# A change to a kernel

A Trainium2 kernel in raw Bass. Each change is traced through the code before it is run; then its result is given, and at the end why.

## The inputs

From the reference program:

~~~python
D_MODEL = 1024
BATCH = 1
SEQ = 256
DEPTH = 2
N_A_LAYERS = DEPTH // 2
N_B_LAYERS = DEPTH - N_A_LAYERS
MIX_W = D_MODEL
MEM_LEN = 256
MEM_HEADS = 4
MEM_HEAD_DIM = 64
MEM_W = MEM_HEADS * MEM_HEAD_DIM
SEQ_MIX_W = MIX_W - MEM_W
HGRN_EXPAND = 128
HGRN_HEADS = SEQ_MIX_W // HGRN_EXPAND
HGRN_DK = HGRN_EXPAND
HGRN_DV = SEQ_MIX_W // HGRN_HEADS
HGRN_CHUNK = 64
SB_HEAD_DIM = 64
SB_HEADS = SEQ_MIX_W // SB_HEAD_DIM
SB_BLOCK = 128
A_IN_W = 4 * SEQ_MIX_W + MEM_W
B_IN_W = SEQ_MIX_W + MEM_W
N_GROUPS = 4
EXPERTS_PER_GROUP = 4
N_EXPERTS = N_GROUPS * EXPERTS_PER_GROUP
TOP_K_IN_GROUP = 2
D_EXPERT = 256
DEEPNORM_ALPHA = (2 * DEPTH) ** 0.25
DEEPNORM_BETA = (8 * DEPTH) ** -0.25
LN_EPS = 1e-5
RMS_EPS = 1e-6
DEPTH_2 = 1
N_MIXERS = 2
N_ATTN_LAYERS = (DEPTH_2 + N_MIXERS - 1) // N_MIXERS
N_SSM_LAYERS = DEPTH_2 // N_MIXERS
ATTN_HEAD_DIM = 64
ATTN_HEADS = D_MODEL // ATTN_HEAD_DIM
Q_BLOCK = 128
SSM_EXPAND = 2
SSM_D_INNER = SSM_EXPAND * D_MODEL
SSM_HEAD_DIM = 64
def setup_inputs(seed=0):
    out = dict(first_inputs(seed))
    for name, value in second_inputs(seed + 1).items():
        if name != "x":
            out[name + "_2"] = value
    return out
def setup_inputs(seed=0):
    import zlib
    import numpy as np
    out = dict(_drawn_inputs(seed))
    spreads = {}
    factors = {'mem': 3.185,
     'a_gnorm': 8.0,
     'w_mem_kv': 3.141,
     'b_group': 8.0,
     'b_router': 8.0,
     'ln_mix_b_2': 2.844,
     'ffn_conv_b_2': 8.0,
     'ln_ffn_b_2': 2.956,
     'ple_b_gate_2': 24.108}
    for name, (base, spread) in spreads.items():
        noise = np.random.default_rng([zlib.crc32(name.encode()), seed]).standard_normal(out[name].shape)
        drawn = base * np.exp(spread * noise) if base else spread * noise
        out[name] = __import__('jax').numpy.asarray(drawn.astype(out[name].dtype))
    for name, factor in factors.items():
        out[name] = (out[name] * factor).astype(out[name].dtype)
    return out
~~~

## The kernel

This version passes the check below. Parts that the changes do not touch are left out, as marked.

~~~python
import math
from contextlib import ExitStack
import concourse.bass as bass
from concourse import mybir
F32 = mybir.dt.float32
F32R = mybir.dt.float32r
I32 = mybir.dt.int32
I8 = mybir.dt.int8
ALU = mybir.AluOpType
ACT = mybir.ActivationFunctionType
AX = mybir.AxisListType.X
P = 128
D = 1024
T = 256
TB = T // P
KC = D // P
# ... lines 17 to 27 left out
FFN = 2816
FC = FFN // P
ALPHA = 4 ** 0.25
ALPHA_2 = 2 ** 0.25
# ... lines 32 to 36 left out
HALF = 2048
RING = 4
# ... lines 39 to 41 left out
_sizes = [("A_Q", 3), ("A_F", 3), ("A_IG", 6), ("A_QM", 1), ("MK0", 1), ("MV0", 1),
          ("MV1", 1), ("O0", 4), ("MK1", 1), ("E0", 0), ("B_V", 3), ("B_KQ", 7),
          ("O1", 4), ("E1", 0),
          ("C_V", 4), ("C_QK", 8), ("O2", 4), ("PP", 1), ("UP", 22), ("DN", 11), ("PG", 4)]
AT = {}
_at = 0
for _name, _k in _sizes:
    AT[_name] = _at
# ... lines 50 to 89 left out
SETS = {"x": 0, "mem": 2, "O0": 4, "L1": 6, "L3": 10, "p": 14, "L4": 15, "L5": 19}
# ... lines 91 to 127 left out
    last = {}
# ... lines 129 to 134 left out
        self.eng, self.sem, self.n, self.dyn = eng, sem, 0, None
# ... lines 136 to 150 left out
def build(nc, a, out, FAST_LIMIT=SLOTS):
    ctx = ExitStack()
    with ctx:
# ... lines 154 to 160 left out
        def sem(name):
            if name not in sems:
                sems[name] = ctx.enter_context(nc.semaphore(name))
            return sems[name]
        raw = sb("raw", [P, RING, HALF])
        w_hi = sb("w_hi", [P, RING, HALF], F32R)
        w_lo = sb("w_lo", [P, RING, HALF], F32R)
        x_res = sb("x_res", [P, TB, D])
        xt = sb("xt", [P, 2, KC, T], F32R)
        xt_hi, xt_lo = xt[:, 0, :, :], xt[:, 1, :, :]
        mixed = sb("mixed", [P, TB, D])
        gain = sb("gain", [P, 2, D])
        mt_hi = sb("mt_hi", [P, KC, T], F32R)
        mt_lo = sb("mt_lo", [P, KC, T], F32R)
# ... lines 175 to 185 left out
        before = sb("before", [P, P])
# ... lines 187 to 195 left out
        r_w = sb("r_w", [P, 2, KC, 20])
        ln_fm = sb("ln_fm", [P, 2, 2, KC])
# ... lines 198 to 200 left out
        f_w = sb("f_w", [P, KC, 2, 16], F32R)
# ... lines 202 to 205 left out
        conv = sb("conv", [P, 4, FC])
# ... lines 207 to 216 left out
        hi_as_raw = over("hi_as_raw", "w_hi", [P, RING, HALF])
        lo_as_raw = over("lo_as_raw", "w_lo", [P, RING, HALF])
        x_slots = [over("x_slots0", "mt_hi", [P, KC, T]), over("x_slots1", "mt_lo", [P, KC, T])]
# ... lines 220 to 234 left out
        r_beta = ar(8192, 2, KC, 20)
        r_part = ar(8512, 2, 4, 20)
        x_hi, x_lo = (t[:].rearrange("p (b k) t -> p b (k t)", b=TB) for t in (xt_hi, xt_lo))
        xt_raw = ar(0, KC, T)
# ... lines 239 to 249 left out
        lo_split = sem("lo_split")
        half_used = sem("half_used")
# ... lines 252 to 256 left out
        def w_half(h, part):
            return part[:, h % RING, :]
# ... lines 259 to 270 left out
        def _(sp):
# ... lines 272 to 290 left out
            def put(make):
                nonlocal h
                if h >= RING:
                    sp.wait_ge(lo_split, h - RING + 1)
# ... lines 295 to 298 left out
            def experts(layer):
# ... lines 300 to 303 left out
                for n, (kind, e, half) in enumerate(STREAM):
# ... lines 305 to 309 left out
                    elif s < RING:
                        sp.wait_ge(lo_split, base - RING + s + 1)
                    else:
                        sp.wait_ge(half_used, base - RING + (s - RING) // 2 + 1)
                    r, landed = slab(layer, n), slab_sem(layer, n)
                    if kind == "G":
                        for i in range(2):
                            cs = slice(HALF // 2 * i, HALF // 2 * i + HALF // 2)
# ... lines 318 to 330 left out
            for c in range(2):
                cs = slice(512 * c, 512 * c + 512)
# ... lines 333 to 387 left out
            for j in range(FC // 2):
                put(fm(wu2, FFN + 256 * j))
                put(fm(wu2, 256 * j))
            for j in range(FC // 2):
# ... lines 392 to 398 left out
            for n, (b, at, width) in enumerate(GATE_TILES):
                sp.wait_ge(sem("result"), n + 1)
                cs = slice(at, at + width)
# ... lines 402 to 415 left out
        def _(pool):
# ... lines 417 to 462 left out
            whole_w = small_w[:, 0:2, :].rearrange("p l (k e) -> p l k e", k=KC)
            for o, part in ((r_w[:], 0), (r_beta, 1)):
                scale = ln_fm[:, :, part, :].rearrange("p l (k o) -> p l k o", o=1).to_broadcast([P, 2, KC, 20])
# ... lines 466 to 477 left out
            for b in range(3):
                n += 1
                power(n, slice(4 * b, 4 * b + 4))
            for turn in range(6):
                for b in range(TB):
                    n += 1
                    power(n, slice(b, b + 1))
# ... lines 485 to 509 left out
        ff_a = ar(2048, FC, T)
# ... lines 511 to 545 left out
        def ff_banks(j, q):
            at = 4 * ((j + 1) % 2) + 2 * q
            return psum[:, at:at + 2, :]
# ... lines 549 to 552 left out
        def small_parts(part):
            return [(f_w[:, :, part, :], small_w[:, 2, 0:128].rearrange("p (k e) -> p k e", k=KC))]
        @block.tensor
        def _(pe):
            def mm(o, l, r, start, stop, skip=False):
                return pe.matmul(o, l, r, start=start, stop=stop, skip_group_check=skip)
# ... lines 559 to 567 left out
            def fm_half(name, xh, xl, s=None, after=nothing):
                h, _, banks, _ = UNITS[name]
                free(name)
                if h:
                    pe.wait_ge(lo_split, h + 1)
                fm_products(h, banks[0], xh, xl, s, after)
            def fm_products(h, bank, xh, xl, s=None, after=nothing):
                wh, wl = (w_half(h, w).rearrange("p (k n) -> p k n", k=8) for w in (w_hi, w_lo))
                order = [(c, k) for c in range(2) for k in range(KC)]
                if s is not None:
                    order.sort(key=lambda v: v[1] // 4)
                for n, (c, k) in enumerate(order):
                    if s is not None and c == 0 and k % 4 == 0:
                        if h == 0:
                            pe.wait_ge(*((sem("first_lo"), 1) if k == 0 else (lo_split, 1)))
                        split_ready(s + k // 4)
                    ws = slice(P * c, P * c + P)
                    for i, (x, w) in enumerate(passes(xh[:, k, :], xl[:, k, :], wh[:, k, ws], wl[:, k, ws])):
                        last = mm(psum[:, bank, T * c:T * c + T], w, x, n == 0 and i == 0,
                                  n == 2 * KC - 1 and i == 2, skip=True)
                    if n == 2 * KC - 1:
                        last.then_inc(half_used, 1)
                    after((n + 1) / (2 * KC))
# ... lines 591 to 594 left out
            def tm256_block(name, b, xh, xl, after=nothing, ks=range(KC)):
                h, _, banks, _ = UNITS[name]
                pe.wait_ge(lo_split, h + 1)
                wh, wl = (w_half(h, w).rearrange("p (k n) -> p k n", k=8) for w in (w_hi, w_lo))
                for k in ks:
                    ts = slice(P * b, P * b + P)
                    for i, (x, w) in enumerate(passes(xh[:, k, ts], xl[:, k, ts], wh[:, k, :], wl[:, k, :])):
                        last = mm(psum[:, banks[0], 256 * b:256 * b + 256], x, w,
                                  b == 0 and k == 0 and i == 0, b == 1 and k == KC - 1 and i == 2, skip=True)
                    if (b, k) == (1, KC - 1):
                        last.then_inc(half_used, 1)
                    after((KC * b + k + 1) / (2 * KC))
            def tm_half(h, half, banks, xh, xl, after=nothing):
                pe.wait_ge(lo_split, h + 1)
                wh, wl = (w_half(h, w).rearrange("p (k n) -> p k n", k=4) for w in (w_hi, w_lo))
                for b in range(TB):
                    for kk in range(4):
                        k = 4 * half + kk
                        ts = slice(P * b, P * b + P)
                        for i, (x, w) in enumerate(passes(xh[:, k, ts], xl[:, k, ts], wh[:, kk, :], wl[:, kk, :])):
                            last = mm(psum[:, banks[b], :], x, w, k == 0 and i == 0, k == KC - 1 and i == 2)
                        if (b, kk) == (1, 3):
                            last.then_inc(half_used, 1)
                        after((4 * b + kk + 1) / 8)
            def tm_block(h, half, b, bank, xh, xl):
                pe.wait_ge(lo_split, h + 1)
                wh, wl = (w_half(h, w).rearrange("p (k n) -> p k n", k=4) for w in (w_hi, w_lo))
                ts = slice(P * b, P * b + P)
                for kk in range(4):
                    k = 4 * half + kk
                    for i, (x, w) in enumerate(passes(xh[:, k, ts], xl[:, k, ts], wh[:, kk, :], wl[:, kk, :])):
                        last = mm(psum[:, bank, :], x, w, k == 0 and i == 0, k == KC - 1 and i == 2, skip=True)
                if b:
                    last.then_inc(half_used, 1)
# ... lines 629 to 639 left out
            def turn_block(s, n, b):
                pe.wait_ge(tr_lo, s)
                for k in range(KC):
# ... lines 643 to 647 left out
            def keep_busy(n, bank):
                for _ in range(n):
                    mm(psum[:, bank, :], zeros_r[:], zeros_r[:].rearrange("p (o n) -> p o n", o=1)
                       .to_broadcast([P, 4, P]), True, True)
            def split_ready(s):
                pe.wait_ge(tr_lo, s + 1)
# ... lines 654 to 661 left out
            keep_busy(9, 4)
# ... lines 663 to 665 left out
            keep_busy(3, 0)
# ... lines 667 to 669 left out
            for j in range(3):
                fm_half(f"A_Q{j}", xt_hi, xt_lo, 0)
# ... lines 672 to 674 left out
            for j in range(3):
                fm_half(f"A_F{j}", xt_hi, xt_lo)
# ... lines 677 to 701 left out
            for n, h in enumerate(A_HALVES):
# ... lines 703 to 708 left out
                if name.startswith("A_IG"):
                    if h == UNITS[name][0]:
                        free(name)
                    tm_half(h, h - UNITS[name][0], UNITS[name][2], xt_hi, xt_lo, step_after)
                elif name == "A_QM":
                    fm_half(name, xt_hi, xt_lo, None, step_after)
# ... lines 715 to 718 left out
            def mem_scores(layer, qm, h, bank):
                rows = slice(64 * (h % 2), 64 * (h % 2) + 64)
# ... lines 721 to 746 left out
            for p in range(3):
                for hh in range(2):
                    h = 2 * p + hh
                    cs = slice(P * h, P * h + P)
# ... lines 751 to 757 left out
            for h in range(4):
# ... lines 759 to 761 left out
                if h == 3:
                    pe.wait_ge(sem("mixed_ready"), 2)
                    turn(SETS["O0"], mixed, 0)
                    mem_product(0, 3, MEM_BANK[3])
                tm256_block("MV1", h // 2, mt_hi, mt_lo, ks=range(4 * (h % 2), 4 * (h % 2) + 4))
            def project(s):
# ... lines 768 to 770 left out
                split_ready(s)
                for half, j in ((0, 0), (0, 1)):
                    for b in range(TB):
                        if j == 0:
                            free(f"O0{b}")
                        tm_block(base + 2 * half + j, half, b, 2 * b + j, xt_hi, xt_lo)
                split_ready(s + 1)
                for j in range(2):
                    last = tm_block(base + 2 + j, 1, 0, j, xt_hi, xt_lo)
# ... lines 780 to 783 left out
                for j in range(2):
                    tm_block(base + 2 + j, 1, 1, 2 + j, xt_hi, xt_lo)
                    if j == 0:
                        turn_raw(0, 0)
            def project_chunks(layer, ks, b, js=(0, 1)):
                taken, chunks = (sem("b_taken"), B_CHUNK) if layer == 1 else (sem("fox_taken"), list(range(KC)))
                order = O_ROWS[layer][0] + O_ROWS[layer][1]
                for j in js:
                    for k in ks:
# ... lines 793 to 795 left out
                        pe.wait_ge(lo_split, h + 1)
                        pe.wait_ge(taken, chunks.index(k) + 1)
                        wh, wl = (w_half(h, w).rearrange("p (k n) -> p k n", k=4)[:, kk, :] for w in (w_hi, w_lo))
                        ts = slice(P * b, P * b + P)
                        for i, (x, w) in enumerate(passes(mt_hi[:, k, ts], mt_lo[:, k, ts], wh, wl)):
                            last = mm(psum[:, 2 * b + j, :], x, w, k == order[0] and i == 0,
                                      k == order[-1] and i == 2, skip=True)
                        if b and kk == 3:
                            last.then_inc(half_used, 1)
# ... lines 805 to 817 left out
            def raw_logits(layer, b):
                for k in range(KC):
                    if k % 4 == 0:
                        pe.wait_ge(sem("raw_out"), 4 * layer + 2 * b + k // 4 + 1)
                    last = mm(psum[:, 4 + b, 0:20], xt_raw[:, k, P * b:P * b + P], r_w[:, layer, k, :],
                              k == 0, k == KC - 1)
                last.then_inc(sem("raw_logits"), 1)
            def logits_of(w, n, s, b, bank):
                for k in range(KC):
                    if k % 4 == 0:
                        split_ready(s + 2 * b + k // 4)
                    for i, x in enumerate((xt_hi, xt_lo)):
                        last = mm(psum[0:2 * n, bank, P * b:P * b + P], w[:, k, :, :].rearrange("p a e -> p (a e)"),
                                  x[:, k, P * b:P * b + P], k == 0 and i == 0, k == KC - 1 and i == 1)
# ... lines 832 to 839 left out
            def experts(layer):
# ... lines 841 to 851 left out
                def between(share):
# ... lines 853 to 859 left out
                if layer == 0:
                    fm_half("MK1", mt_hi, mt_lo, None, between)
                else:
                    turn_raw(1, 1)
                    keep_busy(3, 7)
                    raw_logits(1, 1)
                    keep_busy(8, 7)
                    count_chosen()
                    keep_busy(7, 7)
                pe.wait_ge(sem("placed"), layer + 1)
                load = pe.value_load(load_max[0:1, 0:1], min_val=0, max_val=T)
                def gather_block(g, r, bank, b):
                    for k in range(2 * r, 2 * r + 2):
                        for x in (x_hi, x_lo):
                            last = mm(psum[:, bank, T * (k % 2):T * (k % 2) + T], x[:, b, P * k:P * k + P],
                                      perms[g % 2][:, b, :], b == 0 and k % 2 == 0 and x is x_hi,
                                      b == 1 and k % 2 == 1 and x is x_lo, skip=True)
# ... lines 877 to 890 left out
                def gates_of(g):
                    if g == 0:
                        pe.wait_ge(sem("gated"), layer + 1)
                    for q in range(2):
                        for e in range(2):
                            j = 2 * q + e
                            for b in range(TB):
                                last = mm(psum[SLOTS * e:SLOTS * e + SLOTS, 5, q:q + 1],
                                          perms[g % 2][:, b, SLOTS * j:SLOTS * j + SLOTS].bitcast(F32),
                                          r_gate[:, b, 4 * g + j:4 * g + j + 1], b == 0, b == 1, skip=True)
                    last.then_inc(s["slot_gates"], 1)
                def scatter(p, closing=False):
                    for c in range(2):
                        for y, ready in ((y_hi, "y_hi"), (y_lo, "y_lo")):
                            pe.wait_ge(s[ready], 2 * p + c + 1)
                            for b in range(TB):
                                last = mm(psum[:, 2 * b + c, :], slots_t[:, p // 2 % 2, p % 2, P * b:P * b + P],
                                          y[:, c, :], False, closing and y is y_lo, skip=True)
# ... lines 909 to 912 left out
                def gate_up(p, after=nothing):
# ... lines 914 to 918 left out
                    for half in range(2):
# ... lines 920 to 923 left out
                        for kk in range(4):
# ... lines 925 to 927 left out
                            for e in range(2):
                                j = 2 * (p % 2) + e
                                last = mm(psum[SLOTS * e:SLOTS * e + SLOTS, gu_bank(p), :],
                                          xs[:, k, SLOTS * j:SLOTS * j + SLOTS], w[e][:, kk, :],
                                          k == 0, k == KC - 1, skip=True)
# ... lines 933 to 942 left out
                def down(p):
# ... lines 944 to 948 left out
                    for c in range(2):
                        for f in range(2):
                            for e in range(2):
                                last = mm(psum[SLOTS * e:SLOTS * e + SLOTS, Y_BANK[c], :],
                                          ht[:, p % 2, f, SLOTS * e:SLOTS * e + SLOTS],
                                          w[e][:, f, 512 * c:512 * c + 512], f == 0, f == 1, skip=True)
# ... lines 955 to 994 left out
                def dense_path():
                    xd = x_slots[0]
                    def down_all(p):
                        n = DN_AT[p]
                        pe.wait_ge(ht_ready, pair_of(layer, p + 1))
                        for e in range(2):
                            weights_in(n + e)
                            w = slab(layer, n + e).rearrange("p (k n) -> p k n", k=2)
                            for c in range(2):
                                for b in range(TB):
                                    for f in range(2):
                                        last = mm(psum[:, 2 * b + c, :], ht[:, e, f, P * b:P * b + P],
                                                  w[:, f, 512 * c:512 * c + 512], False, False, skip=True)
# ... lines 1008 to 1011 left out
                    for b in range(TB):
                        for k in range(KC):
# ... lines 1014 to 1018 left out
                    for p in range(PAIRS):
                        if p:
                            pe.wait_ge(ht_ready, pair_of(layer, p))
                        for half in range(2):
                            for e in range(2):
# ... lines 1024 to 1026 left out
                                for b in range(TB):
                                    for kk in range(4):
                                        k = 4 * half + kk
                                        last = mm(psum[:, 4 + 2 * e + b, :], xd[:, k, P * b:P * b + P], w[:, kk, :],
                                                  k == 0, k == KC - 1)
# ... lines 1032 to 1042 left out
                    for c in range(2):
                        for b in range(TB):
                            mm(psum[:, 2 * b + c, :], zeros_r[:], zeros_row, False, True, skip=True)\
# ... lines 1046 to 1057 left out
            project(SETS["O0"])
            experts(0)
            t = SETS["L1"]
            keep_busy(12, 4)
            turn_block(t, 1, 0)
            keep_busy(4, 4)
            for half in range(2):
                split_ready(t + half)
                tm_block(AT["B_V"] + half, half, 0, 0, xt_hi, xt_lo)
            turn_block(t, 1, 1)
            tm256_block("B_V1", 0, xt_hi, xt_lo)
            for half in range(2):
                split_ready(t + 2 + half)
                tm_block(AT["B_V"] + half, half, 1, 2, xt_hi, xt_lo)
            tm256_block("B_V1", 1, xt_hi, xt_lo)
            for name in ("B_K0", "B_Q0"):
                fm_half(name, xt_hi, xt_lo)
            def scores(u):
# ... lines 1076 to 1080 left out
                if kind == "M":
                    for b in range(TB):
                        for hh in range(2):
                            rows = slice(64 * hh, 64 * hh + 64)
# ... lines 1085 to 1089 left out
                rows = [slice(64 * hh, 64 * hh + 64) for hh in range(2)]
                for hh in range(2):
                    mm(o[hh][:, 0:T], b_k[rows[hh], p, 0:P], b_q[rows[hh], p, :], True, False, skip=True)
                for hh in range(2):
                    mm(o[hh][:, T:T + P], b_k[rows[hh], p, P:T], b_q[rows[hh], p, P:T], False, False, skip=True)
                for hh in range(2):
                    last = mm(two_blocks(o[hh]), ident_r[:], twice(bias_sb_r), False, True, skip=True)
# ... lines 1097 to 1101 left out
            def middle(u):
# ... lines 1103 to 1108 left out
                for hh in range(2):
                    o, sp = psum[:, slot(u) + hh, :], b_s[:, p % 2, hh, :]
                    mm(o[:, 0:384], neg_from[:], sp[:, 0:384], False, False, skip=True)
                    last = mm(o[:, P:T], neg_ones[:], sp[:, T:384], False, True, skip=True)
                last.then_inc(sem("sb_log"), 1)
            def product(u):
                kind, p = B_UNITS[u]
                if kind == "M":
                    pe.wait_ge(sem("mem_pt"), 4 + 2 * p + 2)
                    for m in range(2):
                        for hh in range(2):
                            h = 2 * p + hh
                            last = mm(psum[64 * hh:64 * hh + 64, slot(u), 0:T], mem_v[:, 1, m, 64 * h:64 * h + 64],
                                      mem_work(1, h)[:, m, :], m == 0, m == 1, skip=True)
# ... lines 1123 to 1126 left out
            def weighted_values(u, p, w):
                for n, cols, out_cols in ((0, slice(0, T), slice(0, T)), (1, slice(T, 384), slice(P, T))):
                    for hh in range(2):
                        cs = slice(64 * (2 * p + hh), 64 * (2 * p + hh) + 64)
                        last = mm(psum[64 * hh:64 * hh + 64, slot(u), out_cols], mixed[:, n, cs], w[:, hh, cols],
                                  n == 0, n == 1, skip=True)
                return last
            def b_fill(u):
                if u < len(B_FILL):
                    fm_half(B_FILL[u], xt_hi, xt_lo)
# ... lines 1137 to 1153 left out
            t = SETS["L3"]
            keep_busy(12, 4)
            turn_block(t, 3, 0)
            keep_busy(4, 4)
            for j in range(2):
                for half in range(2):
                    split_ready(t + half)
                    tm_block(AT["C_V"] + 2 * j + half, half, 0, j, xt_hi, xt_lo)
# ... lines 1162 to 1165 left out
            for half in range(2):
                tm_block(AT["C_V"] + half, half, 1, 2, xt_hi, xt_lo)
            logits_back(16, f_both, 4)
            for half in range(2):
                tm_block(AT["C_V"] + 2 + half, half, 1, 3, xt_hi, xt_lo)
            fm_half("C_Q0", xt_hi, xt_lo)
# ... lines 1172 to 1183 left out
            fm_half("C_K0", xt_hi, xt_lo, None, turn_sums)
            pe.wait_ge(sem("c_split"), 2)
            pe.wait_ge(sem("pick_ready"), 1)
            def fox_scores(p):
# ... lines 1188 to 1193 left out
                rows = [slice(64 * hh, 64 * hh + 64) for hh in range(2)]
                for hh in range(2):
                    mm(o[hh][:, 0:P], c_q[rows[hh], p, 0:P], c_k[rows[hh], p, 0:P], True, False, skip=True)
                for hh in range(2):
                    mm(o[hh][:, P:384], c_q[rows[hh], p, P:T], c_k[rows[hh], p, :], False, False, skip=True)
                for hh in range(2):
                    h = 2 * p + hh
                    mm(o[hh][:, 0:384], c_pick[:, h:h + 1].to_broadcast([P, P]), c_rows,
                       False, False, skip=True)
                for hh in range(2):
                    last = mm(two_blocks(o[hh]), ident_r[:], twice(bias_fox_r), False, True, skip=True)
# ... lines 1205 to 1215 left out
            def c_fill(u):
                if u < len(C_FILL):
                    fm_half(C_FILL[u], xt_hi, xt_lo)
# ... lines 1219 to 1233 left out
            def row_block(h, b, xh, xl, bank, first, last_one):
                pe.wait_ge(lo_split, h + 1)
                wh, wl = (w_half(h, w).rearrange("p (k n) -> p k n", k=2) for w in (w_hi, w_lo))
                ts = slice(P * b, P * b + P)
                for n in range(2):
                    for f in range(2):
                        for i, (x, w) in enumerate(passes(xh[:, f, ts], xl[:, f, ts],
                                                          wh[:, f, 512 * n:512 * n + 512],
                                                          wl[:, f, 512 * n:512 * n + 512])):
                            last = mm(psum[:, bank + 2 * b + n, :], x, w, first and f == 0 and i == 0,
                                      last_one and f == 1 and i == 2)
                if b:
                    last.then_inc(half_used, 1)
                return last
            def down_block(j, b):
                pe.wait_ge(sem("fa_lo"), j + 1)
                q = 2 * (j % 4)
                last = row_block(AT["DN"] + j, b, mt_hi[:, q:q + 2, :], mt_lo[:, q:q + 2, :], 0, j == 0,
                                 j == FC // 2 - 1)
                if b == 0 and j == FC // 2 - 1:
                    last.then_inc(sem("down_b0"), 1)
            finish_projection(2)
            turn_block(SETS["L4"], 4, 0)
            split_ready(SETS["p"])
            for b in range(TB):
# ... lines 1259 to 1274 stand in the diff
                            mm(o, wh[:, k, ws], xt[:, :, k, :], k == 0, False, skip=True)
# ... lines 1276 to 1286 stand in the diff
                down_block(j, 1)
            for b in range(TB):
                for j in range(FC // 2 - 2, FC // 2):
                    down_block(j, b)
            def gate_tile(n, after=nothing):
                b, at, width = GATE_TILES[n]
                ts = slice(P * b, P * b + P)
                o = psum[:, GATE_BANK[n], 0:width]
                for k in range(KC):
                    h = AT["PG"] + 2 * (at // 512) + k // 4
                    if k % 4 == 0:
                        split_ready(SETS["L5"] + 2 * b + k // 4)
                        pe.wait_ge(lo_split, h + 1)
                    ws = slice(at % 512, at % 512 + width)
                    wh, wl = (w_half(h, w).rearrange("p (k n) -> p k n", k=4)[:, k % 4, ws] for w in (w_hi, w_lo))
                    for i, (x, w) in enumerate(passes(xt_hi[:, k, ts], xt_lo[:, k, ts], wh, wl)):
                        last = mm(o, x, w, k == 0 and i == 0 and n < len(GATE_TILES) - 1, k == KC - 1 and i == 2,
                                  skip=True)
                    after(k)
                last.then_inc(sem("gate_done"), 1)
            def turn_second(k):
                if k == 5:
                    turn_block(SETS["L5"], 5, 1)
            pe.wait_ge(sem("pp_out"), 2)
            pe.wait_ge(sem("pl_bias_in"), 16)
            keep_busy(3, 4)
            turn_block(SETS["L5"], 5, 0)
            mm(psum[:, GATE_BANK[-1], 0:LAST_WIDTH], ones[0:1, :], pl_bias[0:1, D - LAST_WIDTH:D], True, False, skip=True)
            keep_busy(1, 4)
# ... lines 1316 to 1320 left out
        def _(act):
# ... lines 1322 to 1326 left out
            def round_to(upto):
                while done[0] < min(upto, limit[0]):
                    h = done[0]
                    act.wait_ge(raw_in[h % RING], 32 * fills(h))
                    if h >= RING:
                        act.wait_ge(half_used, h - RING + 1)
                    if slab_freed("hi", h):
                        act.wait_ge(slab_used, slab_freed("hi", h))
                    fn(w_half(h, w_hi), w_half(h, raw), ACT.Copy).then_inc(hi_split, 1)
                    done[0] += 1
            def used(h):
                round_to(h + 1 + AHEAD)
                act.wait_ge(half_used, h + 1)
            def split_set(s):
                act.wait_ge(tr_done, s + 1)
                dst, c0 = (mt_hi, 4 * (s - 2)) if s in (2, 3) else (xt_hi, 4 * (s % 2))
# ... lines 1343 to 1345 left out
            def split_block(s, b):
                for c in range(2):
                    act.wait_ge(tr_done, s + 2 * b + c + 1)
                    fn(of_block(xt_hi, b)[:, c, :, :], turned(b)[:, c, :, :], ACT.Copy).then_inc(tr_hi, 1)
# ... lines 1350 to 1355 left out
            fn(w_hi[:, 0, 0:HALF // 2], raw[:, 0, 0:HALF // 2], ACT.Copy).then_inc(sem("first_hi"), 1)
            split_set(1)
            act.wait_ge(raw_in[0], 32)
            fn(w_hi[:, 0, HALF // 2:], raw[:, 0, HALF // 2:], ACT.Copy).then_inc(hi_split, 1)
# ... lines 1360 to 1454 left out
            split_set(SETS["O0"])
            round_to(AT["O0"] + 2)
            def experts(layer):
# ... lines 1458 to 1464 left out
                def round_x(b):
                    act.wait_ge(ln_done, 8 * layer + 2 * b + 2)
                    act.wait_ge(half_used, AT[f"O{layer}"] + 4)
# ... lines 1468 to 1553 left out
            act.wait_ge(half_used, AT["MV1"] + 1)
# ... lines 1555 to 1559 left out
            split_block(SETS["L1"], 0)
            round_to(AT["B_V"] + 4)
            split_block(SETS["L1"], 1)
# ... lines 1563 to 1602 left out
            split_block(SETS["L3"], 0)
            round_to(AT["C_V"] + 4)
            split_block(SETS["L3"], 1)
# ... lines 1606 to 1612 left out
            act.wait_ge(tr_done, SETS["p"] + 1)
# ... lines 1614 to 1618 left out
            def fox_probs(p):
# ... lines 1620 to 1622 left out
                for hh in range(2):
                    for b in range(TB):
                        c = 4 * (p % 4) + 2 * hh + b
                        cols = slice(0, P) if b == 0 else slice(P, 384)
# ... lines 1627 to 1631 left out
                if p >= 2:
                    act.wait_ge(sem("fox_o"), p - 1)
                fn(c_pt[:, p % 2, :, :], psum[:, slot(p):slot(p) + 2, 0:384], ACT.Copy).then_inc(sem("fox_pt"), 1)
            for u in range(10):
                if u >= 2:
                    out_high(sem("fox_o"), sem("fox_hi"), u - 2, u - 2)
                if 1 <= u <= 8:
                    fox_pt(u - 1)
                if u < 8:
                    fox_probs(u)
                if u in (0, 2, 4):
                    copy_unit(C_FILL[u], pair(c_q, u // 2 + 1), 0, HD_SCALE)
                elif u < 7:
                    round_to(AT["C_QK"] + 2 + u + 4 if u < 6 else AT["O2"] + 4)
                elif u == 8:
                    round_to(AT["O2"] + 6)
            def pp_copy(b):
                fn(pp[b], psum[:, 4 + 2 * b:6 + 2 * b, :].rearrange("p c n -> p (c n)"), ACT.Copy)\
                    .then_inc(sem("pp_out"), 1)
            split_block(SETS["L4"], 0)
            round_to(AT["UP"] + 2)
            act.wait_ge(sem("pp_first"), 1)
            pp_copy(0)
            split_block(SETS["L4"], 1)
            round_to(AT["UP"] + 3)
            act.wait_ge(half_used, AT["PP"] + 1)
            pp_copy(1)
            def ff_pair(j, i=None):
                h = AT["UP"] + 2 * j
                def at(n, per):
                    return n if i is None else i * per + n
                if i is None:
                    used(h)
                else:
                    hh = h + 3
                    act.wait_ge(raw_in[hh % RING], at(32 * fills(hh), 32))
                    act.wait_ge(half_used, at(hh - RING + 1, 4))
                    fn(w_half(hh, w_hi), w_half(hh, raw), ACT.Copy).then_inc(hi_split, 1)
                    act.wait_ge(half_used, at(h + 1, 4))
                def low_part(at_col, q):
                    o = mixed[:, j % 2, at_col:at_col + 512].rearrange("p (c t) -> p c t", c=2)
                    return fn(o, ff_banks(j, q)[:, :, T:2 * T], ACT.Copy)
                low_part(0, 0).then_inc(sem("ff_low"), 1)
                act.wait_ge(sem("ff_sum"), at(j + 1, 2))
                for c in range(2):
                    k = 2 * j + c
                    w2, bb = ((conv[:, t, k:k + 1] if i is None else conv[:, t, bass.ds(i * 4 + k, 1)])
                              for t in (2, 3))
                    last = fn(ff_t[:, j % 2, T * c:T * c + T], mixed[:, j % 2, T * c:T * c + T],
                              ACT.Identity, bias=bb, scale=w2)
                last.then_inc(sem("ff_mid"), 1)
                if i is None:
                    used(h + 1)
                else:
                    hh = h + 4
                    act.wait_ge(raw_in[hh % RING], at(32 * fills(hh), 32))
                    act.wait_ge(half_used, at(hh - RING + 1, 4))
                    fn(w_half(hh, w_hi), w_half(hh, raw), ACT.Copy).then_inc(hi_split, 1)
                act.wait_ge(sem("ff_conv"), at(j + 1, 2))
                fn(ff_g[:, j % 2, :], ff_t[:, j % 2, :], ACT.Gelu).then_inc(sem("ff_gelu"), 1)
                act.wait_ge(half_used, at(h + 2, 4))
                low_part(512, 1).then_inc(sem("ff_val_low"), 1)
            act.preload_act_table_set("gelu_and_others")
            with act.Fori(0, FC // 4) as i:
                for j in range(2):
                    act.wait_ge(sem("ff_free"), i * 2 + (j + 1))
                    ff_pair(j, i)
            done[0] += 20
            def row_round(j):
                if j >= 4:
                    act.wait_ge(half_used, AT["DN"] + j - 3)
# ... lines 1703 to 1705 left out
            act.wait_ge(sem("ff_free"), FC // 2 + 1)
# ... lines 1707 to 1709 left out
            act.wait_ge(sem("ff_free"), FC // 2 + 2)
            for j in range(FC // 2):
                round_to(AT["DN"] + j + 4)
                if j + 4 < FC // 2:
                    row_round(j + 4)
            act.preload_act_table_set("sigmoid_and_others")
            split_block(SETS["L5"], 0)
            round_to(HALVES)
            split_block(SETS["L5"], 1)
# ... lines 1719 to 1727 left out
        def _(dve):
            own = Tally(dve, sem("dve_own"))
            done = [0]
            def split_half(h, up):
                dve.wait_ge(hi_split, up)
                return dve.tensor_tensor(w_half(h, w_lo), w_half(h, raw), w_half(h, w_hi).bitcast(F32),
                                         ALU.subtract).then_inc(lo_split, 1)
            limit = [AT["E0"]]
            def split_to(upto):
                while done[0] < min(upto, limit[0]):
                    h = done[0]
                    if h >= RING:
                        dve.wait_ge(half_used, h - RING + 1)
# ... lines 1741 to 1744 left out
            def used(h, ahead=AHEAD):
                split_to(h + 1 + ahead)
                dve.wait_ge(half_used, h + 1)
            def rest(o, whole, hi):
                return dve.tensor_tensor(o, whole, hi.bitcast(F32), ALU.subtract)
            def split_set(s):
# ... lines 1751 to 1753 left out
                else:
                    hi, lo, c0 = xt_hi, xt_lo, 4 * (s % 2)
# ... lines 1756 to 1759 left out
            def split_block(s, b):
                for c in range(2):
                    dve.wait_ge(tr_hi, s + 2 * b + c + 1)
                    rest(of_block(xt_lo, b)[:, c, :, :], turned(b)[:, c, :, :], of_block(xt_hi, b)[:, c, :, :])\
                        .then_inc(tr_lo, 1)
# ... lines 1765 to 1780 left out
            rest(w_lo[:, 0, 0:HALF // 2], raw[:, 0, 0:HALF // 2], w_hi[:, 0, 0:HALF // 2]).then_inc(sem("first_lo"), 1)
            split_set(1)
            dve.wait_ge(hi_split, 1)
            rest(w_lo[:, 0, HALF // 2:], raw[:, 0, HALF // 2:], w_hi[:, 0, HALF // 2:]).then_inc(lo_split, 1)
# ... lines 1785 to 1798 left out
            def forget(j):
                if j:
                    dve.wait_ge(sem("g_ready"), j)
                dve.wait_ge(half_used, AT["A_F"] + j + 1)
# ... lines 1803 to 1841 left out
            def a_scale(st):
# ... lines 1843 to 1849 left out
                if i == len(LEVELS):
                    x3 = x.rearrange("p (h t) -> p h t", h=2)
                    lo, up = slice(0, P), slice(P, T)
# ... lines 1853 to 1910 left out
            def mem_peak(layer, h, bank):
                n = 4 * layer + h
                dve.wait_ge(sem("mem_scores"), n + 1)
                c = slice(2 * h, 2 * h + 2)
# ... lines 1915 to 1917 left out
            def mem_take(layer, h, bank):
                dve.wait_ge(sem("mem_out"), 4 * layer + h + 1)
                c = slice(2 * h, 2 * h + 2)
# ... lines 1921 to 1928 left out
            for p in range(3):
                dve.wait_ge(sem("squared"), p + 1)
                c = slice(4 * p, 4 * p + 4)
# ... lines 1932 to 1954 left out
            split_set(SETS["O0"])
            split_to(AT["O0"] + 2)
            def norm(n, alpha, ready, then, whole=False, between=0, upto=0, scaled=0):
                first = 3 + 2 * n
                eps = LN_EPS / alpha ** 2 if whole else LN_EPS
                def add(b, c):
                    cs = slice(512 * c, 512 * c + 512)
# ... lines 1962 to 1970 left out
                def scale(b):
                    x, g = x_res[:, b, :], gain[:, 0, :]
                    src = x
                    if whole:
                        x, g = (v.rearrange("p (c n) -> p c n", c=2) for v in (x, g))
                        src = psum[:, 2 * b:2 * b + 2, :]
                    own.link(dve.scalar_tensor_tensor(x, src, mv[:, b, 0:1], g, ALU.subtract, ALU.mult))
                def shift(b):
                    dve.wait_ge(rstd_ready, first + b + 1)
                    for c in range(2):
                        cs = slice(512 * c, 512 * c + 512)
                        x = x_res[:, b, cs]
                        dve.scalar_tensor_tensor(x, x, rstd[:, b:b + 1], gain[:, 1, cs], ALU.mult, ALU.add)\
                            .then_inc(ln_done, 1)
                for b in range(TB):
                    if whole:
                        for c in range(2):
                            ready(b, c)
                            measure(b, c)
                    else:
                        ready(b)
                        add(b, 0)
                        add(b, 1)
                        if b and n == 5:
                            split_block(then, 0)
                        own.settle(1)
                        measure(b, 0)
                        own.settle(1)
                        if n % 2 == 0:
                            dve.nop().then_inc(drained_v, 1)
                        measure(b, 1)
                    own.settle()
                    gather_stats(b)
                    dve.wait_ge(gain_in, 32 * (n + 1))
                    if b and whole:
                        split_block(then, 0)
                    if b:
                        split_to(between)
                    scale(b)
                    if b:
                        split_to(scaled)
                    shift(b)
                if n == 4:
                    split_block(then, 0)
                split_to(upto)
                split_block(then, 1)
            def projected(layer):
                def ready(b):
                    h = AT[f"O{layer}"]
                    split_to(h + ((6, 6), (5, 5), (6, 6))[layer][b])
                    if b == 0:
                        dve.wait_ge(sem("o_done"), layer + 1)
                    else:
                        dve.wait_ge(half_used, h + 4)
                return ready
            def summed(layer):
                return lambda b, c: dve.wait_ge(sem("moe_done"), 4 * layer + 2 * c + b + 1)
            def place(layer, g):
                at = r_at[:, :, 4 * g:4 * g + 4].rearrange("p b (e o) -> p b e o", o=1)
                dve.tensor_tensor(perms[g % 2][:].rearrange("p b (e t) -> p b e t", t=SLOTS),
                                  slot_no[:, 0:SLOTS].rearrange("p (b e t) -> p b e t", b=1, e=1)
                                  .to_broadcast([P, TB, 4, SLOTS]),
                                  at.to_broadcast([P, TB, 4, SLOTS]), ALU.is_equal)\
                    .then_inc(sem(f"perm_ready{layer}"), 1)
            def mix_norm(layer):
                n, ready = 2 * layer, projected(layer)
                sum_ready = sem("sum_ready")
                def sums(b):
                    for c in range(2):
                        cs = slice(512 * c, 512 * c + 512)
# ... lines 2041 to 2054 left out
                def shift(b):
                    dve.wait_ge(rstd_ready, 3 + 2 * n + b + 1)
                    for c in range(2):
                        cs = slice(512 * c, 512 * c + 512)
# ... lines 2059 to 2193 left out
            norm(1, ALPHA, summed(0), whole=True, then=SETS["L1"], between=AT["B_V"] + 2, upto=AT["B_V"] + 4)
# ... lines 2195 to 2212 left out
            def mem_norm(h):
                dve.wait_ge(sem("mem_prob"), 4 + h + 1)
                c = slice(2 * h, 2 * h + 2)
# ... lines 2216 to 2244 left out
            norm(3, ALPHA, summed(1), whole=True, then=SETS["L3"], between=AT["C_V"] + 2, upto=AT["C_V"] + 4)
# ... lines 2246 to 2267 left out
            dve.wait_ge(tr_hi, SETS["p"] + 1)
# ... lines 2269 to 2279 left out
                dve.tensor_scalar(peak[:, c:c + 4], peak[:, c:c + 4], -1.0, None, ALU.mult)\
                    .then_inc(sem("fox_peak"), 1)
            def fox_norm(p):
                c = 4 * (p % 4)
                dve.wait_ge(sem("fox_p"), p + 1)
                own.link(dve.reciprocal(total[:, c:c + 4], total[:, c:c + 4]))
                for hh in range(2):
                    for b in range(TB):
                        w = c_p[:, p % 2, hh, 0:P] if b == 0 else c_p[:, p % 2, hh, P:384]
                        at = c + 2 * hh + b
                        last = dve.tensor_scalar(w, w, total[:, at:at + 1], None, ALU.mult)
                last.then_inc(sem("fox_norm"), 1)
            for u in range(10):
                if u >= 2:
                    out_low(sem("fox_hi"), sem("fox_taken"), u - 2, u - 2)
                if u < 8:
                    fox_peak(u)
                    fox_norm(u)
                if u in (1, 3, 5):
                    copy_unit(C_FILL[u], pair(c_k, u // 2 + 1), 1, ahead=2)
                if u < 7:
                    split_to(AT["C_QK"] + 2 + u + 4 if u < 6 else AT["O2"] + 4)
                if u == 8:
                    split_to(AT["O2"] + 5)
            norm(4, ALPHA_2, projected(2), then=SETS["L4"])
            split_to(AT["UP"] + 3)
            def ff_pair(j, i=None):
                h = AT["UP"] + 2 * j
                def at(n, per):
                    return n if i is None else i * per + n
                def both_parts(at_col, q):
                    o = mixed[:, j % 2, at_col:at_col + 512].rearrange("p (c t) -> p c t", c=2)
                    return dve.tensor_tensor(o, o, ff_banks(j, q)[:, :, 0:T], ALU.add)
                if i is None:
                    split_to(h + 1 + AHEAD)
                else:
                    hh = h + 3
                    dve.wait_ge(half_used, at(hh - RING + 1, 4))
                    split_half(hh, at(hh + 1, 4))
                dve.wait_ge(sem("ff_low"), at(j + 1, 2))
                both_parts(0, 0).then_inc(sem("ff_sum"), 1)
                dve.wait_ge(sem("ff_mid"), at(j + 1, 2))
                for lag, tap in ((1, 1), (2, 0)):
                    for c in range(2):
                        k = 2 * j + c
                        w = conv[:, tap, k:k + 1] if i is None else conv[:, tap, bass.ds(i * 4 + k, 1)]
                        o = ff_t[:, j % 2, T * c + lag:T * c + T]
                        last = dve.scalar_tensor_tensor(o, mixed[:, j % 2, T * c:T * c + T - lag], w, o,
                                                        ALU.mult, ALU.add)
# ... lines 2329 to 2333 left out
                if i is None:
                    split_to(h + 2 + AHEAD)
                    dve.wait_ge(half_used, h + 2)
                else:
                    hh = h + 4
                    dve.wait_ge(half_used, at(hh - RING + 1, 4))
                    split_half(hh, at(hh + 1, 4))
                    dve.wait_ge(half_used, at(h + 2, 4))
# ... lines 2342 to 2346 left out
                dve.tensor_tensor(fa.rearrange("p k t -> p (k t)"), ff_g[:, j % 2, :], mixed[:, j % 2, 512:1024],
                                  ALU.mult).then_inc(sem("ff_free"), 1)
            loop_own = Tally(dve, sem("conv_own"))
            dve.nop().then_inc(sem("ff_free"), 2)
            with dve.Fori(0, FC // 4) as i:
# ... lines 2352 to 2354 left out
            loop_own.leave(FC // 4)
            done[0] += 20
            dve.wait_ge(sem("ff_free"), FC // 2 + 1)
# ... lines 2358 to 2366 left out
            dve.wait_ge(sem("ff_free"), FC // 2 + 2)
            for j in range(FC // 2):
                split_to(min(AT["DN"] + j + 4, AT["PG"] + 2))
                if j + 4 < FC // 2:
                    row_rest(j + 4)
            def downed(b):
                if b == 0:
                    dve.wait_ge(sem("down_b0"), 1)
                else:
                    dve.wait_ge(half_used, AT["DN"] + FC // 2)
            norm(5, ALPHA_2, downed, then=SETS["L5"], between=AT["PG"] + 3, scaled=HALVES)
            dve.wait_ge(sem("pl_bias_in"), 16)
            def gate_sum(n):
                b, at, width = GATE_TILES[n]
                cs = slice(at % 512, at % 512 + width)
# ... lines 2382 to 2384 left out
            def gate_out(n):
                b, at, width = GATE_TILES[n]
                cs = slice(at, at + width)
# ... lines 2388 to 2391 left out
            dve.wait_ge(sem("pp_out"), 2)
# ... lines 2393 to 2430 left out
~~~

## The check

Each version is built for the chip and then run in the instruction-level simulator with its race detector on. The run must end, and the outputs must be finite and agree with the reference within bounds. A version can fail by a data race, a semaphore race, a deadlock, NaN or inf, wrong values, a read of memory that it has not written, or a refusal by the build. The simulator fills memory that was never written with NaN and refuses most reads of bytes that still belong to an earlier tile.

## Change 1, to the kernel above

~~~diff
--- before.py
+++ after.py
@@ -1259,16 +1259,31 @@
                 last = row_block(AT["PP"], b, ht_hi[:, 0, :, :], ht_lo[:, 0, :, :], 4, True, True)
                 if b == 0:
                     last.then_inc(sem("pp_first"), 1)
+            def first_up(b):
+                split_ready(SETS["L4"] + 2 * b + 1)
+                for q in range(2):
+                    h = AT["UP"] + q
+                    pe.wait_ge(lo_split, h + 1)
+                    pe.wait_ge(sem("pp_out"), q + 1)
+                    wh, wl = (w_half(h, w).rearrange("p (k n) -> p k n", k=8) for w in (w_hi, w_lo))
+                    ts = slice(P * b, P * b + P)
+                    for c in range(2):
+                        o, ws = ff_banks(0, q)[:, c, :], slice(P * c, P * c + P)
+                        for k in range(KC):
+                            mm(o.rearrange("p (s t) -> p s t", s=2)[:, :, ts], wh[:, k, ws], xt[:, :, k, ts],
+                               b == 0 and k == 0, False, skip=True)
+                            last = mm(o[:, ts], wl[:, k, ws], xt_hi[:, k, ts], False, b == 1 and k == KC - 1,
+                                      skip=True)
+                    if b:
+                        last.then_inc(half_used, 1)
+            first_up(0)
             turn_block(SETS["L4"], 4, 1)
-            pe.wait_ge(sem("pp_out"), 1)
-            keep_busy(5, 4)
-            split_ready(SETS["L4"] + 3)
+            pe.wait_ge(sem("ff_free"), 1)
+            first_up(1)
             def up_pair(j, h, i=None):
                 for q in range(2):
                     pe.wait_ge(lo_split, h + q + 1 if i is None else i * 4 + (h + q + 1))
                     wh, wl = (w_half(h + q, w).rearrange("p (k n) -> p k n", k=8) for w in (w_hi, w_lo))
-                    if j == 0:
-                        pe.wait_ge(sem("pp_out"), q + 1)
                     for c in range(2):
                         o, ws = ff_banks(j, q)[:, c, :], slice(P * c, P * c + P)
                         for k in range(KC):
@@ -1276,11 +1291,9 @@
                             last = mm(o[:, 0:T], wl[:, k, ws], xt_hi[:, k, :], False, k == KC - 1, skip=True)
                     last.then_inc(half_used, 1)
             with pe.Fori(0, FC // 4) as i:
-                for j in range(2):
+                for j in range(1, 3):
                     pe.wait_ge(sem("ff_free"), i * 2 + (j + 1))
-                    up_pair(j, AT["UP"] + 2 * j, i)
-            pe.wait_ge(sem("ff_free"), FC // 2)
-            up_pair(0, AT["UP"] + 20)
+                    up_pair(j % 2, AT["UP"] + 2 * j, i)
             pe.wait_ge(sem("ff_free"), FC // 2 + 1)
             for j in range(FC // 2 - 2):
                 down_block(j, 0)
~~~

### Trace

1. The diff, hunk by hunk.
   - Hunk 1 adds `first_up(b)`. It waits on `tr_lo` through `split_ready`, and on `lo_split` and `pp_out`. It writes the banks of `ff_banks(0, q)` from `w_hi`/`w_lo` halves UP and UP+1 and from `xt`, for one 128-token block, and for b = 1 it adds 1 to `half_used` per q.
   - It calls `first_up(0)` before `turn_block(SETS["L4"], 4, 1)` and `first_up(1)` after it, behind `ff_free >= 1`. It drops the `pp_out >= 1` wait, `keep_busy(5, 4)` and `split_ready(SETS["L4"] + 3)`.
   - It drops the `pp_out` wait inside `up_pair` for j == 0.
   - Hunk 2 changes the loop from j = 0, 1 to j = 1, 2 with `up_pair(j % 2, ...)`, and removes the tail pair at UP+20.

2. Constants. `_sizes` ends O2 4, PP 1, UP 22, DN 11, PG 4, so AT["PP"] = AT["O2"]+4 and AT["UP"] = AT["O2"]+5. SETS gives p = 14, L4 = 15, L5 = 19, so the L4 set owns four `tr_done`/`tr_hi`/`tr_lo` counts: 16 and 17 for block 0, 18 and 19 for block 1. FC = 22, FC//4 = 5, FC//2 = 11.

3. Bank legality of `first_up`. `ff_banks(0, q)` gives at = 4 + 2q, so q = 0 uses banks 4, 5 and q = 1 uses banks 6, 7. `o` is one bank of 512 fp32. `o.rearrange("p (s t) -> p s t", s=2)[:, :, ts]` is [P, 2, 128], and `xt[:, :, k, ts]` is also [P, 2, 128], so shapes match. The low-weight product goes to `o[:, ts]`, 128 columns against `xt_hi[:, k, ts]`, also 128.

4. Does splitting the accumulation over b break the written bits? Only b == 0, k == 0 has start set, once per bank. By the Trainium skill's PSUM page, that clears the bits of the whole bank and sets those of the columns written. Block 1's columns are still clear when `first_up(1)` begins, so its first product overwrites and later ones add. This holds provided nothing else writes banks 4 to 7 in between. The banks of `turn_block` are in lines left out, so that part stays open.

5. Who frees banks 4 to 7? `row_block(AT["PP"], b, ..., 4, ...)` writes banks 4 + 2b + n, and `pp_copy(b)` reads `psum[:, 4 + 2 * b:6 + 2 * b, :]`, then adds 1 to `pp_out`. `pe.wait_ge(sem("pp_out"), q + 1)` therefore guards q = 0 with copy 0 and q = 1 with copy 1. Memory is protected. The question is whether the second increment can come that early.

6. The ScalarE stream at this point, in order: `split_block(SETS["L4"], 0)`, `round_to(AT["UP"] + 2)`, `act.wait_ge(sem("pp_first"), 1)`, `pp_copy(0)`, `split_block(SETS["L4"], 1)`, `round_to(AT["UP"] + 3)`, `act.wait_ge(half_used, AT["PP"] + 1)`, `pp_copy(1)`. Thus `pp_out` reaches 2 only after `split_block(SETS["L4"], 1)`, whose first line with c = 0 is `act.wait_ge(tr_done, s + 2 * b + c + 1)`, i.e. `tr_done >= 18`.

7. Who brings `tr_done` to 18? Block 0's transposes account for 16 and 17, since `split_block(…, 0)` consumes those counts. Count 18 belongs to block 1, whose transposes are `turn_block(SETS["L4"], 4, 1)` on TensorE. The increment inside lies in left-out lines, but the set numbering (L4 = 15, L5 = 19) leaves no other source. In the new order that call follows `first_up(0)`.

8. Joining steps 6 and 7: in `first_up(0)`, q = 1, TensorE needs `pp_out >= 2`; ScalarE gives it after `tr_done >= 18`; TensorE gives that only after `first_up(0)`. Each engine follows its own instruction stream, so neither can pass the other. This is a cycle.

9. The wait that stands just before it, `pe.wait_ge(lo_split, h + 1)`, needs checking too. For q = 0, h = UP, UP+1 splits are needed. `projected(2)` runs `split_to(h + 6)` with h = AT["O2"], which is AT["UP"]+1, so half UP is split: satisfied. For q = 1, UP+2 splits are needed.

10. Where does VectorE split half UP+1? `norm(4, ALPHA_2, projected(2), then=SETS["L4"])` leaves `between`, `upto` and `scaled` at 0, so `split_to` adds nothing there. Inside, n == 4 runs `split_block(then, 0)`, then `split_to(0)`, then `split_block(then, 1)`, which waits for `tr_hi >= 18`. Only afterwards comes `split_to(AT["UP"] + 3)`. `tr_hi` 18 comes from ScalarE's block-1 split, which waits for `tr_done` 18. So TensorE already stops one line earlier, at `lo_split >= UP+2`, on a second cycle through VectorE and ScalarE.

11. Could the earlier code reach that count? In the fox loop, u == 8 gives `split_to(AT["O2"] + 5)`, which is UP, less than UP+1. The largest prior call is O2+6. No printed call covers half UP+1 earlier. In the old order the block-1 turn preceded these waits, so both chains could move.

12. `first_up(0)`'s other waits are sound: `split_ready(15 + 0 + 1)` asks `tr_lo >= 17`, which VectorE's `split_block(then, 0)` supplies before block 1. `pp_out >= 1` is met by `pp_copy(0)`, which stands behind `round_to(AT["UP"] + 2)` and the wait on `pp_first`, and ahead of `split_block(SETS["L4"], 1)`.

13. Remaining places. `dve.nop().then_inc(sem("ff_free"), 2)` would cover `ff_free >= 1`. The loop trips are i = 0: waits 2 and 3, halves UP+2, UP+3 then UP+4, UP+5; i = 2: waits 6 and 7, pairs 5 and 6; i = 4: waits 10 and 11, halves UP+18, UP+19 then UP+20, UP+21. With `first_up` covering UP and UP+1, all 11 pairs appear once. `i * 4 + (h + q + 1)` for the last is 16 + UP+4+2 = UP+22, correct.
    `ff_banks(j % 2, q)` alternates banks consistently with the consumers' `ff_banks(j, q)`. `half_used` gains one per half in order. The dropped `split_ready(SETS["L4"] + 3)` reappears in `first_up(1)` as 15 + 2 + 1 = 18, the same count.

14. Weighing. The loop renumbering, shapes, and bank guards close, with the transpose banks left open by step 4. The stop in `first_up(0)` at q = 1 needs no particular timing: TensorE holds the block-1 transposes behind `lo_split >= UP+2` and `pp_out >= 2`, and both of these lie behind those transposes. The forecast is a deadlock, met before any wrong result could be read out.

Verdict before the run: it deadlocks (chance of passing: 3 in 100).

### Result

The version deadlocked.

~~~text
DeadlockException: Deadlock detected!
simulate(): machine quiescent with 11 timeline(s) still parked — deadlock:
  Core 0: DVE waits for ACT, ACT waits for PE, PE waits for DVE.
  The program has branches, so an instruction said to be still to come may never run.
  Core 0: DVE is stuck at I-9506 (TensorTensor, kernel.py:1762): tr_hi (Sem119) is 17 and must be >= 18. ACT I-7915 (Activation, kernel.py:1338) would add 1, but ACT is stuck at it; 5 more instructions would add to it.
  Core 0: ACT is stuck at I-7915 (Activation, kernel.py:1338): tr_done (Sem118) is 17 and must be >= 18. PE I-6188 (Matmult, kernel.py:645) would add 1, but comes 37 instructions after I-6150, where PE is stuck; 5 more instructions would add to it.
  Core 0: PE is stuck at I-6150 (EventSemaphore, just before kernel.py:558): lo_split (Sem114) is 53 and must be >= 54. DVE I-9511 (TensorTensor, kernel.py:1746) would add 1, but comes 3 instructions after I-9506, where DVE is stuck; 19 more instructions would add to it.
  Core 0: PL is stuck at I-776 (Tenso
~~~

## Trying a fix

Step 10 found this cycle, and step 8 its twin on `pp_out`. `AT["UP"]` is 52, so PE's `lo_split` 53 against 54 is `UP+2` in `first_up(0)`, q = 1. ACT's `tr_done` and DVE's `tr_hi`, both 17 against 18, await the held block-1 turn. The PL line is cut.

~~~diff
--- before.py
+++ after.py
@@ -1260,7 +1260,7 @@
                 if b == 0:
                     last.then_inc(sem("pp_first"), 1)
-            def first_up(b):
+            def first_up(b, qs=range(2)):
                 split_ready(SETS["L4"] + 2 * b + 1)
-                for q in range(2):
+                for q in qs:
                     h = AT["UP"] + q
                     pe.wait_ge(lo_split, h + 1)
@@ -1277,7 +1277,8 @@
                     if b:
                         last.then_inc(half_used, 1)
-            first_up(0)
+            first_up(0, (0,))
             turn_block(SETS["L4"], 4, 1)
             pe.wait_ge(sem("ff_free"), 1)
+            first_up(0, (1,))
             first_up(1)
             def up_pair(j, h, i=None):
~~~

Before the block-1 turn only q = 0 runs, needing `lo_split` 53 and `pp_out` 1, both available. After it, VectorE and ScalarE can supply 54 and 2. Each bank still starts with block 0, and `half_used` still rises in half order, once per q. The remaining risk is the left-out turn banks, likely 2 and 3, and a fault in the renumbered loop that the deadlock hid. Chance of passing: 87 in 100.

The patched version passed the check.

The pass confirms that `first_up` accumulates right with block 0 opening each bank, and that the renumbered loop works in the simulator; the patched version was not run on a chip. The patch cures the fault. The only wait it adds is a second `split_ready(SETS["L4"] + 1)`, in `first_up(0, (1,))`, and the first call has already met it. It gives up part of the change: the q = 1 products of block 0 no longer precede `turn_block(SETS["L4"], 4, 1)`. "likely 2 and 3" was a guess at left-out lines, which the pass does not prove.

## Why change 1 failed

The deciding rule, from the code, is that no engine passes its own wait: work placed in front of an instruction may not wait for anything that other engines produce only after that instruction. The kernel before the change was protected because TensorE issued the block 1 transposes before it waited for the split of the second UP half or for the second copy of `pp_copy`.

The Trainium skill's page on debugging hangs lists unsatisfiable semaphore waits as a cause, so a chip would hang too (not run).

The trace in hindsight. The forecast was right. Steps 9 to 11 decided it. Step 8's ring through `pp_out` is real in the code but lies behind the first stop, as step 10 said; the message does not show it. The patched version removes both rings by moving the q = 1 products of block 0 behind the transposes.

Step 7 placed the `tr_done` increment in left-out lines by the set numbering; the message confirms that a TensorE matmul still to come would add it. Step 4's doubt about the banks of `turn_block` is settled only in part. In the patched version the transposes still run between the two blocks of q = 0, and the values agree, so they do not spoil banks 4 and 5. Banks 6 and 7 are now first written by `first_up` after the transposes, so the pass does not test an accumulation of `first_up` there across the transposes.

To carry over. When work on one engine is moved ahead of the transposes that feed other engines, take each wait in the moved block and check that its increment does not stand, in the other engines' streams, behind a wait on those transposes, whether that wait is direct or goes through a third engine, as VectorE's wait on `tr_hi` does here.
